# Down-projection schedule of the conv FFN: Strassen groups per half, interleaving of product and plain units, accumulator banks, and some tile paddings

A Trainium2 kernel in Tile, reviewed for correctness before it was run.

## The reference

~~~python
import math
import jax, jax.numpy as jnp
from jax import lax
import numpy as np
D_MODEL = 2048
BATCH = 1
SEQ = 256
DEPTH = 2
GRID_W = 64
N_MIXERS = 2
HEAD_DIM = 128
A_HEADS = 16
A_KV_HEADS = 4
ROPE_THETA = 10000.0
A_Q_BLOCK = 128
A_QKV_WIDTH = (A_HEADS + 2 * A_KV_HEADS) * HEAD_DIM
B_GROUPS = ((128, 1), (512, 4), (2048, 16))
B_HEADS_PER_GROUP = 8
B_Q_BLOCK = 64
B_WIDTH = len(B_GROUPS) * B_HEADS_PER_GROUP * HEAD_DIM
B_QKV_WIDTH = 3 * B_WIDTH
REL_BUCKETS = 32
REL_MAX_DISTANCE = 1024
D_FF = 5632
CONV_WIDTH = 3
EPS = 1e-6
NEG_INF = -1e30
N_A_LAYERS = (DEPTH + 1) // 2
N_B_LAYERS = DEPTH // 2
kernel_name = "hybrid_axial_gqa_dilated_convffn_encoder"
def rms_norm(x, gain):
    xf = x.astype(jnp.float32)
    y = xf * lax.rsqrt(jnp.mean(xf * xf, axis=-1, keepdims=True) + EPS) * gain.astype(jnp.float32)
    return y.astype(x.dtype)
def axial_rope(x):
    seq = x.shape[1]
    rows = seq // GRID_W
    row_ids = jnp.repeat(jnp.arange(rows, dtype=jnp.float32), GRID_W)
    col_ids = jnp.tile(jnp.arange(GRID_W, dtype=jnp.float32), rows)
    half = HEAD_DIM // 2
    quarter = half // 2
    inv_freq = ROPE_THETA ** (-jnp.arange(quarter, dtype=jnp.float32) / quarter)
    def rot(xs, pos):
        ang = pos[:, None] * inv_freq[None, :]
        cos = jnp.cos(ang)[None, :, None, :]
        sin = jnp.sin(ang)[None, :, None, :]
        x1, x2 = xs[..., :quarter], xs[..., quarter:]
        return jnp.concatenate([x1 * cos - x2 * sin, x2 * cos + x1 * sin], axis=-1)
    return jnp.concatenate([rot(x[..., :half], row_ids), rot(x[..., half:], col_ids)], axis=-1)
def mixer_a(h, w_qkv, w_o, q_gain, k_gain):
    b, s, _ = h.shape
    qkv = h @ w_qkv
    nq = A_HEADS * HEAD_DIM
    nk = A_KV_HEADS * HEAD_DIM
    q = qkv[..., :nq].reshape(b, s, A_HEADS, HEAD_DIM)
    k = qkv[..., nq:nq + nk].reshape(b, s, A_KV_HEADS, HEAD_DIM)
    v = qkv[..., nq + nk:].reshape(b, s, A_KV_HEADS, HEAD_DIM)
    q = axial_rope(rms_norm(q.astype(jnp.float32), q_gain)).astype(h.dtype)
    k = axial_rope(rms_norm(k.astype(jnp.float32), k_gain)).astype(h.dtype)
    grp = A_HEADS // A_KV_HEADS
    nblk = s // A_Q_BLOCK
    qb = q.reshape(b, nblk, A_Q_BLOCK, A_KV_HEADS, grp, HEAD_DIM).transpose(1, 0, 2, 3, 4, 5)
    scale = HEAD_DIM ** -0.5
    def attend(q_blk):
        logits = jnp.einsum('bqkgd,bskd->bkgqs', q_blk, k).astype(jnp.float32) * scale
        p = jax.nn.softmax(logits, axis=-1).astype(v.dtype)
        return jnp.einsum('bkgqs,bskd->bqkgd', p, v)
    o = lax.map(attend, qb)
    o = o.transpose(1, 0, 2, 3, 4, 5).reshape(b, s, nq)
    return o @ w_o
def t5_bucket(rel):
    nb = REL_BUCKETS // 2
    max_exact = nb // 2
    base = jnp.where(rel > 0, nb, 0)
    n = jnp.abs(rel)
    nf = jnp.maximum(n, 1).astype(jnp.float32)
    large = max_exact + (jnp.log(nf / max_exact) / math.log(REL_MAX_DISTANCE / max_exact)
                         * (nb - max_exact)).astype(jnp.int32)
    large = jnp.minimum(large, nb - 1)
    return base + jnp.where(n < max_exact, n, large)
def dilated_group(q, k, v, rel_bias_g, window, dilation):
    b, s, h, d = q.shape
    half_span = window // (2 * dilation)
    L = s // dilation
    nblk = -(-L // B_Q_BLOCK)
    Lp = nblk * B_Q_BLOCK
    kv_len = B_Q_BLOCK + 2 * half_span
    qs = q.reshape(b, L, dilation, h, d)
    ks = k.reshape(b, L, dilation, h, d)
    vs = v.reshape(b, L, dilation, h, d)
    qs = jnp.pad(qs, ((0, 0), (0, Lp - L), (0, 0), (0, 0), (0, 0)))
    pad_kv = ((0, 0), (half_span, Lp - L + half_span), (0, 0), (0, 0), (0, 0))
    ks = jnp.pad(ks, pad_kv)
    vs = jnp.pad(vs, pad_kv)
    blk_start = jnp.arange(nblk) * B_Q_BLOCK
    key_idx = blk_start[:, None] + jnp.arange(kv_len)[None, :]
    kb = ks[:, key_idx]
    vb = vs[:, key_idx]
    qb = qs.reshape(b, nblk, B_Q_BLOCK, dilation, h, d)
    rel = jnp.arange(kv_len)[None, :] - half_span - jnp.arange(B_Q_BLOCK)[:, None]
    bias = rel_bias_g[t5_bucket(rel * dilation)].astype(jnp.float32).transpose(2, 0, 1)
    key_pos = key_idx - half_span
    valid = (jnp.abs(rel) <= half_span)[None] & ((key_pos >= 0) & (key_pos < L))[:, None, :]
    scale = d ** -0.5
    logits = jnp.einsum('bnqchd,bnkchd->bnchqk', qb, kb).astype(jnp.float32) * scale + bias[None, None, None]
    logits = jnp.where(valid[None, :, None, None], logits, NEG_INF)
    m = jnp.max(logits, axis=-1, keepdims=True)
    p = jnp.exp(logits - m)
    l = jnp.sum(p, axis=-1, keepdims=True)
    o = jnp.einsum('bnchqk,bnkchd->bnqchd', p.astype(v.dtype), vb).astype(jnp.float32)
    l_t = l[..., 0].transpose(0, 1, 4, 2, 3)
    o = o / l_t[..., None]
    log_z = (m[..., 0] + jnp.log(l[..., 0])).transpose(0, 1, 4, 2, 3)
    o = o.reshape(b, Lp, dilation, h, d)[:, :L].reshape(b, s, h, d)
    log_z = log_z.reshape(b, Lp, dilation, h)[:, :L].reshape(b, s, h)
    return o, log_z
def mixer_b(h, w_qkv, w_o, rel_bias):
    b, s, _ = h.shape
    n_g = len(B_GROUPS)
    hg = B_HEADS_PER_GROUP
    qkv = (h @ w_qkv).reshape(b, s, n_g, 3, hg, HEAD_DIM)
    outs, log_zs = [], []
    for g, (window, dil) in enumerate(B_GROUPS):
        o, lz = dilated_group(qkv[:, :, g, 0], qkv[:, :, g, 1], qkv[:, :, g, 2],
                              rel_bias[:, g * hg:(g + 1) * hg], window, dil)
        outs.append(o)
        log_zs.append(lz)
    wts = jax.nn.softmax(jnp.stack(log_zs, axis=0), axis=0)
    y = jnp.concatenate([wts[g][..., None] * outs[g] for g in range(n_g)], axis=2)
    y = y.reshape(b, s, B_WIDTH).astype(h.dtype)
    return y @ w_o
def conv_ffn(h, w_up, conv_w, conv_b, w_down):
    u = h @ w_up
    c = u.shape[-1]
    pad = CONV_WIDTH // 2
    u = lax.conv_general_dilated(u, conv_w[:, None, :].astype(u.dtype), window_strides=(1,),
                                 padding=((pad, pad),), dimension_numbers=('NWC', 'WIO', 'NWC'),
                                 feature_group_count=c) + conv_b
    gate, val = jnp.split(u, 2, axis=-1)
    return (jax.nn.silu(gate) * val) @ w_down
def setup_inputs(seed: int = 0) -> dict:
    key = jax.random.key(seed)
    ks = jax.random.split(key, 16)
    f32 = jnp.float32
    nrm = lambda k, shape, sc: jax.random.normal(k, shape, f32) * sc
    return {
        "x": jax.random.normal(ks[0], (BATCH, SEQ, D_MODEL), f32),
        "a_w_qkv": nrm(ks[1], (N_A_LAYERS, D_MODEL, A_QKV_WIDTH), D_MODEL ** -0.5),
        "a_w_o": nrm(ks[2], (N_A_LAYERS, A_HEADS * HEAD_DIM, D_MODEL), (A_HEADS * HEAD_DIM) ** -0.5),
        "a_q_gain": 1.0 + nrm(ks[3], (N_A_LAYERS, HEAD_DIM), 0.02),
        "a_k_gain": 1.0 + nrm(ks[4], (N_A_LAYERS, HEAD_DIM), 0.02),
        "b_w_qkv": nrm(ks[5], (N_B_LAYERS, D_MODEL, B_QKV_WIDTH), D_MODEL ** -0.5),
        "b_w_o": nrm(ks[6], (N_B_LAYERS, B_WIDTH, D_MODEL), B_WIDTH ** -0.5),
        "rel_bias": nrm(ks[7], (REL_BUCKETS, len(B_GROUPS) * B_HEADS_PER_GROUP), 0.5),
        "mix_norm": 1.0 + nrm(ks[8], (DEPTH, D_MODEL), 0.02),
        "ffn_norm": 1.0 + nrm(ks[9], (DEPTH, D_MODEL), 0.02),
        "w_up": nrm(ks[10], (DEPTH, D_MODEL, 2 * D_FF), D_MODEL ** -0.5),
        "conv_w": nrm(ks[11], (DEPTH, CONV_WIDTH, 2 * D_FF), CONV_WIDTH ** -0.5),
        "conv_b": nrm(ks[12], (DEPTH, 2 * D_FF), 0.01),
        "w_down": nrm(ks[13], (DEPTH, D_FF, D_MODEL), D_FF ** -0.5),
        "final_norm": 1.0 + nrm(ks[14], (D_MODEL,), 0.02),
    }
def reference(x, a_w_qkv, a_w_o, a_q_gain, a_k_gain, b_w_qkv, b_w_o, rel_bias,
              mix_norm, ffn_norm, w_up, conv_w, conv_b, w_down, final_norm):
    h = x
    for i in range(DEPTH):
        hn = rms_norm(h, mix_norm[i])
        j = i // N_MIXERS
        if i % N_MIXERS == 0:
            h = h + mixer_a(hn, a_w_qkv[j], a_w_o[j], a_q_gain[j], a_k_gain[j])
        else:
            h = h + mixer_b(hn, b_w_qkv[j], b_w_o[j], rel_bias)
        h = h + conv_ffn(rms_norm(h, ffn_norm[i]), w_up[i], conv_w[i], conv_b[i], w_down[i])
    return rms_norm(h, final_norm)
_drawn_inputs = setup_inputs
def setup_inputs(seed=0):
    import zlib
    import numpy as np
    out = dict(_drawn_inputs(seed))
    spreads = {}
    factors = {'a_q_gain': 8.0,
     'a_k_gain': 8.0,
     'mix_norm': 8.0,
     'conv_b': 5.507,
     'final_norm': 21.625,
     'ffn_norm': 4.929,
     'rel_bias': 3.565}
    for name, (base, spread) in spreads.items():
        noise = np.random.default_rng([zlib.crc32(name.encode()), seed]).standard_normal(out[name].shape)
        drawn = base * np.exp(spread * noise) if base else spread * noise
        out[name] = __import__('jax').numpy.asarray(drawn.astype(out[name].dtype))
    for name, factor in factors.items():
        out[name] = (out[name] * factor).astype(out[name].dtype)
    return out
~~~

## The kernel before

This version passed the check below.

Parts that the change does not touch are left out, as marked.

~~~python
from contextlib import ExitStack
import concourse.bass as bass
import concourse.tile as tile
from concourse import mybir
from concourse._compat import with_exitstack
F32 = mybir.dt.float32
F32R = mybir.dt.float32r
AF = mybir.ActivationFunctionType
ALU = mybir.AluOpType
AX = mybir.AxisListType
P = 128
D = 2048
NT = 256
NKT = D // P
EPS = 1e-6
NPAIR = 11
NROW = 32 * NPAIR
HALVES = ((0, 6), (6, 11))
SCALE = 128.0 ** -0.5
NRAW, NHL = 6, 3
SKG = (0, 2)
MIX = (("P", 1), ("c", 0), ("P", 2), ("P", 5), ("c", 1), ("P", 3), ("P", 7), ("c", 2), ("P", 6), ("P", 4), ("c", 3))
AHEAD = 45
NWARM = 11
@with_exitstack
def tile_encoder(ctx: ExitStack, tc: tile.TileContext, x, xT, w_a, w_ao, q_gain, k_gain, w_b, w_bo,
                 rel_bias, gains, w_up, conv, w_down, final_norm, rope, ident_c, onehot, out):
    nc = tc.nc
    PS = bass.MemoryType.PSUM
    cpool = ctx.enter_context(tc.tile_pool(name="cpool", bufs=1))
    hpool = ctx.enter_context(tc.tile_pool(name="hpool", bufs=1))
    spool = ctx.enter_context(tc.tile_pool(name="spool", bufs=1))
    small = ctx.enter_context(tc.tile_pool(name="small", bufs=2))
    psp = ctx.enter_context(tc.tile_pool(name="psp", bufs=1, space=PS))
    dpool = ctx.enter_context(tc.tile_pool(name="dpool", bufs=1, space=bass.MemoryType.DRAM))
    ident = cpool.tile([P, P], F32, name="ident")
    gain = cpool.tile([P, 4, NKT], F32, name="gain")
    nhalf = cpool.tile([P, 8], F32, name="nhalf")
    act0 = cpool.tile([P, 8], F32, name="act0")
    nc.gpsimd.memset(nhalf, -0.5)
    ones = cpool.tile([P, P], F32, name="ones")
# ... lines 42 to 45 left out
    h = hpool.tile([P, 2, D], F32, name="h")
    uid = [0]
    def nm(s):
        uid[0] += 1
        return f"{s}_{uid[0]}"
    bank_at = [0, 0]
    def bank(i, name):
        return psp.tile([P, 512], F32, tag=f"b{i}", name=nm(name))
    def ps_tile():
        bank_at[1] = (bank_at[1] + 1) % 4
        return bank(4 + bank_at[1], "ps")
    turn = [0]
    def copy(o, i):
        turn[0] ^= 1
        if turn[0]:
            nc.scalar.activation(o, i, AF.Copy)
        else:
            nc.vector.tensor_copy(o, i)
    pending, spare = [], []
    def start(gen):
        if next(gen, StopIteration) is not StopIteration:
            pending.append(gen)
    def step():
        while pending:
            if next(pending[0], StopIteration) is not StopIteration:
                return
            pending.pop(0)
        if spare and next(spare[0], StopIteration) is StopIteration:
            spare.pop(0)
    def drain(keep=0):
        while len(pending) > keep:
            step()
    free_raw = list(range(NRAW))
    raw_tag = {}
    def new_raw():
        i = free_raw.pop(0)
        t = spool.tile([P, 2, 512], F32, tag=f"raw{i}", name=nm("raw"))
        raw_tag[id(t)] = i, t
        return t
    def done_raw(t):
        free_raw.append(raw_tag.pop(id(t))[0])
    hl_ring = [(spool, i) for i in range(NHL)]
    def new_hl():
        pool, i = hl_ring.pop(0)
        hl_ring.append((pool, i))
        return [pool.tile([P, 2, 512], F32R, tag=f"{t}{i}", name=nm(t)) for t in ("wh", "wl")]
# ... lines 92 to 99 left out
    def load_raw(w, n, kg, s):
        r = new_raw()
        nc.sync.dma_start(r.rearrange("p a c -> p (a c)"), w[n, kg][:, s * 1024:(s + 1) * 1024])
        return r
    def feed_T(acc, lhs, w, n, hh, kgs, first, last):
        rs = []
        for kg in kgs:
# ... lines 107 to 109 left out
            rs.append(rk)
        for i, kg in enumerate(kgs):
            wh, wl = (t.rearrange("p a c -> p (a c)").rearrange("p (k c) -> p k c", c=NT)
                      for t in split_raw(rs[i]))
            end = last and i == len(kgs) - 1
            order = [(kt, j) for kt in range(4) for j in range(2)]
            for kt, j in order:
                nc.tensor.matmul(acc[j], wh[:, kt, j * P:(j + 1) * P], lhs[4 * kg + kt][2],
                                 start=first and i == 0 and kt == 0, stop=False)
            for kt, j in sorted(order, key=lambda o: o[1]) if end else order:
                nc.tensor.matmul(acc[j][:, :NT], wl[:, kt, j * P:(j + 1) * P], lhs[4 * kg + kt][0],
                                 start=False, stop=end and kt == 3)
            step()
    def feed(accs, lhs, kg, wap, first, last, by_m=False, pieces=2, mid=None):
        raws = [new_raw(), new_raw()]
        for i in range(pieces):
# ... lines 126 to 128 left out
            nc.sync.dma_start(r[:, o:o + w], wap[:, i * w:(i + 1) * w])
            if mid is not None:
                mid(i)
        def mms(order):
# ... lines 133 to 140 left out
        for s in range(2):
            r = raws[s]
            if pieces == 4:
# ... lines 144 to 149 left out
                hls.append((wh, wl))
            else:
                hls.append(split_raw(r))
            if not by_m:
                mms([(m, kt) for kt in (2 * s, 2 * s + 1) for m in range(2)])
                step()
        if by_m:
            mms([(m, kt) for m in range(2) for kt in range(4)])
    def new_acc():
        bank_at[0] = (bank_at[0] + 2) % 4
        return [bank(bank_at[0] + m, "acc") for m in range(2)]
    def project(w, n, lhs, kgs, by_m=False):
        accs = new_acc()
        for i, kg in enumerate(kgs):
            end = i == len(kgs) - 1
            feed(accs, lhs, kg, w[n, kg], i == 0, end, by_m and end)
        return accs
    def project2(w, n0, n1, lhs, kgs, late, first_done, hook=None):
        a0, a1 = new_acc(), new_acc()
        early = len(kgs) - late
        for k, part in enumerate((range(early), range(early, len(kgs)))):
            if k == 1:
                drain()
            for accs, n in ((a0, n0), (a1, n1)):
                for i in part:
                    kg = kgs[i]
                    mid = hook and hook(n == n0, kg)
                    feed(accs, lhs, kg, w[n, kg], i == 0, i == len(kgs) - 1,
                         pieces=4 if hook and i < 2 else 2, mid=mid)
                if k == 1 and n == n0:
                    first_done(a0)
        return a1
    def project_pair(w, n0, n1, lhs, forms, units, late, early_done, n0_done):
        home = {1: "M1", 2: "C11", 3: "C12", 4: "C21", 5: "M5", 6: "M6", 7: "M7"}
        place = ("M1", "M5", "M6", "M7", "C11", "C21", "C12", "C22")
        acc = {k: bank((4, 5, 6, 7, 0, 1, 2, 3)[i], "acc") for i, k in enumerate(place)}
        def touched(u):
            return (home[u[2]],) if u[0] == "P" else (("C11", "C21"), ("C12", "C22"))[u[2] // 2]
        first, last = {}, {}
        for i, u in enumerate(units):
            for k in touched(u):
                first.setdefault(k, i)
                last[k] = i
        blocks = {}
        sums = {5: ("11", "12"), 7: ("12", "22"), 6: ("22", "11"), 4: ("21", "22")}
        def block(kg, b):
            if (kg, b) not in blocks:
                blocks[kg, b] = load_raw(w, (n0, n1)[int(b[1]) - 1], kg, int(b[0]) - 1)
            return blocks[kg, b]
        def prepare(u):
            kind, kg, p = u
            if kind == "P" and p in sums:
# ... lines 202 to 204 left out
                if p == 6:
                    done_raw(blocks.pop((kg, "11")))
                elif p == 4:
                    done_raw(blocks.pop((kg, "22")))
        last_s = max(i for i, u in enumerate(units) if u[0] == "P")
        for i, (kind, kg, p) in enumerate(units):
            if i == late:
                drain()
            if kind == "c":
                r = load_raw(w, (n0, n1)[p // 2], kg, p % 2)
            else:
                b = {1: "11", 2: "21", 3: "22", 5: "11", 7: "12", 6: "22", 4: "21"}[p]
                r = block(kg, b)
            if i + 1 < len(units):
                prepare(units[i + 1])
            wh, wl = split_raw(r, kind == "c" or p in (7, 4))
            if kind == "P" and p in (7, 4):
                blocks.pop((kg, b))
            todo = []
            if kind == "c":
                for j in range(2):
                    for m, k in enumerate(touched((kind, kg, p))):
                        todo.append((k, *at(lhs[4 * kg + 2 * (p % 2) + j], m), j))
            else:
                xh, xl = forms[kg][p]
                for j in range(2):
                    todo.append((home[p], xh[:, j * P:(j + 1) * P], xl[:, j * P:(j + 1) * P], j))
            fresh = {k for k in acc if first[k] == i}
            for k, xh, xl, j in todo:
                nc.tensor.matmul(acc[k], xh, wh[:, j, :], start=k in fresh, stop=False)
                fresh.discard(k)
                nc.tensor.matmul(acc[k], xl, wh[:, j, :], start=False, stop=False)
            todo.sort(key=lambda t: (t[0], t[3]))
            for k, xh, xl, j in todo:
                nc.tensor.matmul(acc[k], xh, wl[:, j, :], start=False, stop=last[k] == i and j == 1)
            if i == last_s:
                early_done(acc)
            if i == last["C21"]:
                n0_done(acc)
            step()
        return acc
    def split(hi, lo, src):
        if lo is None:
# ... lines 248 to 256 left out
    def at(e, m):
        return e[m] if isinstance(e, list) else tuple(t[:, m * P:(m + 1) * P] for t in e[:2])
    def mm3(o, lhsT, rhs, ls, rs, start, stop):
        (lh, ll), (rh, rl) = lhsT, rhs
# ... lines 261 to 266 left out
    def pair_tile(pool, shape, tag, bufs=1, whole=False):
        if whole:
            return pool.tile(shape, F32, tag=tag + "h", name=nm(tag), bufs=bufs), None
        return tuple(pool.tile(shape, F32R, tag=tag + c, name=nm(tag + c), bufs=bufs) for c in "hl")
    def new_hT(kt):
        t = hpool.tile([P, 2 * NT], F32R, tag=f"x{kt}", name=nm("xh"))
        return t[:, :NT], t[:, NT:], t
    def new_slot(kt):
        return (hpool.tile([P, NT], F32R, tag=f"ah{kt}", name=nm("ah")),
                hpool.tile([P, NT], F32R, tag=f"al{kt}", name=nm("al")))
    def new_slots(kts):
        return {kt: new_slot(kt) for kt in kts}
    def sumsq_cols(ss, n, junk):
        for m in range(2):
            nc.scalar.activation(junk(), h[:, m, n * 512:(n + 1) * 512], AF.Square,
                                 accum_out=ss[:, m, n:n + 1])
    def block_T(o, s, b, g):
# ... lines 284 to 286 left out
    def late_transpose(hT, n, g, pool, tag):
# ... lines 288 to 291 left out
        if n < 3:
            t = pool.tile([P, 4, NT], F32, tag=tag, name=nm("tT"))
# ... lines 294 to 313 left out
    def rsqrt_mean(dst, ss, n):
        w = ss.shape[-1]
        ms = small.tile([P, w], F32, tag="ms", name=nm("ms"))
        nc.vector.tensor_scalar(ms, ss, 1.0 / n, EPS, op0=ALU.mult, op1=ALU.add)
        nc.gpsimd.tensor_tensor(dst, ms, nhalf[:, :w], ALU.pow)
    warm = spool.tile([P, 2, 512], F32R, tag="wl0", name="warm")
# ... lines 320 to 323 left out
    def finish_rstd(ss):
        tot = small.tile([P, 2], F32, tag="tot", name=nm("tot"))
        nc.vector.tensor_reduce(tot, ss, axis=AX.X, op=ALU.add)
        rstd = small.tile([P, 2], F32, tag="rstd", name=nm("rstd"))
# ... lines 328 to 333 left out
    def new_ss():
        return small.tile([P, 2, 4], F32, tag="ss", name=nm("ss"))
    def junk_of(pool):
        return lambda: pool.tile([P, 512], F32, tag="junk", name=nm("junk"))
    def bcast_rstd(rbc, rstd, pool, more):
        dg = pool.tile([P, 2, P], F32, name=nm("dg"))
# ... lines 340 to 346 left out
    def ffn(l, hT, ss_in, g_next, last, side=None):
        with tc.tile_pool(name=nm("fpool"), bufs=1) as fp:
            junk = junk_of(fp)
            rstd = finish_rstd(ss_in)
            part = small.tile([P, 2], F32, tag="part", name=nm("part"), bufs=1)
            hTn, ss = {}, new_ss()
            fin = []
            cr = fp.tile([P, 3, P], F32, name=nm("cr"))
            rows = conv[l].rearrange("b o (r c) -> (b o r) c", c=P)
            nc.gpsimd.dma_start(cr[:, 0:2, :], rows[0:2 * P].rearrange("(a p) c -> p a c", p=P))
            nc.gpsimd.dma_start(cr[:NROW - 2 * P, 2, :], rows[2 * P:NROW])
            cw = fp.tile([P, NROW], F32, name=nm("cw"))
            def taps():
                t = ps_tile()
                for a in range(3):
                    w = min(P, NROW - a * P)
                    nc.tensor.transpose(t[:, a * P:a * P + w], cr[:w, a, :], ident[:w, :w])
                nc.vector.tensor_copy(cw, t[:, :NROW])
            def tap(n, j, i):
                k = 16 * n + 4 * (0, 2, 1, 3)[i] + j
                return cw[:, k:k + 1]
            us = [fp.tile([P, 2, 258], F32, name=nm("u")) for _ in range(3)]
            for u in us:
                nc.gpsimd.memset(u[:, :, P:P + 1], 0.0)
            rbc = fp.tile([P, NT], F32, name=nm("rbc"))
            rb4 = rbc.rearrange("p (m t) -> p m t", m=2)[:, None].to_broadcast([P, 2, 2, P])
            start(bcast_rstd(rbc, rstd, fp, taps))
            def halves(v):
                return v.rearrange("p (m t) -> p m t", m=2)
            def up_post(acc, n, hh, c, after=None):
                u = us.pop(0)
                us.append(u)
                k0 = 2 * hh
                yield
                v = fp.tile([P, 2, NT], F32, tag="v", name=nm("v"), bufs=2)
                for j in range(2):
                    nc.scalar.activation(v[:, j], acc[j][:, NT:], AF.Copy)
                    nc.vector.tensor_tensor(v[:, j], acc[j][:, :NT], v[:, j], ALU.add)
                o = u.rearrange("p j (m t) -> p j m t", m=2)[:, :, :, :P]
                nc.vector.tensor_tensor(o, v.rearrange("p j (m t) -> p j m t", m=2), rb4, ALU.mult)
# ... lines 387 to 396 left out
                if after is None:
                    nc.scalar.activation(c, c, AF.Silu)
                else:
                    yield from after()
            def glu(cg, cv, slots, k0):
                nc.gpsimd.tensor_tensor(cv, cg, cv, ALU.mult)
                yield
                for j in range(2):
                    split(*slots[k0 + j], cv[:, j, :])
            kept = {}
            def glu_forms(cg, cv, fm, hh):
# ... lines 408 to 412 left out
                def tmp():
                    return fp.tile([P, 2, P], F32, tag="st", name=nm("st"), bufs=3)
                if hh == 0:
# ... lines 416 to 423 left out
                    return
                c0 = kept.pop(0)
                s1, s2, s4 = tmp(), tmp(), tmp()
                nc.vector.tensor_tensor(s1, cv[:, :, P:], c0[:, :, P:], ALU.subtract)
                put(2, cv[:, :, :P])
                nc.vector.scalar_tensor_tensor(s2, s1, -1.0, c0[:, :, :P], ALU.mult, ALU.subtract)
                yield
                put(5, s1)
                put(4, cv[:, :, P:])
                nc.vector.tensor_tensor(s4, cv[:, :, :P], s2, ALU.add)
                yield
                put(6, s2)
                put(3, s4)
            kgs = list(range(4))
            for hf, (p0, p1) in enumerate(HALVES):
                slots, forms = {}, {}
                tags = iter([(hpool, k) for k in range(24)] + [(fp, k) for k in range(24, 30)])
                def new_form():
                    pool, k = next(tags)
                    return tuple(pool.tile([P, NT], F32R, tag=f"a{c}{k}", name=nm("a" + c)) for c in "hl")
                for p in range(p0, p1):
                    if p - p0 in SKG:
                        fm = forms[p - p0] = {f: new_form() for f in (1, 7, 2, 5, 4, 6, 3) + (0,) * hf}
                        if hf:
                            for kt in range(4):
                                slots[4 * (p - p0) + kt] = [
                                    tuple(t[:, kt % 2 * P:(kt % 2 + 1) * P] for t in fm[f])
                                    for f in ((1, 0), (2, 4))[kt // 2]]
                    else:
                        slots.update({4 * (p - p0) + j: new_form() for j in range(4)})
                    for hh in range(2):
                        cg = fp.tile([P, 2, NT], F32, tag="cg", name=nm("cg"), bufs=2)
                        cv = fp.tile([P, 2, NT], F32, tag="cv", name=nm("cv"), bufs=2)
                        def after(cg=cg, cv=cv, slots=slots, forms=forms, kg=p - p0, hh=hh):
                            if kg in forms:
                                return glu_forms(cg, cv, forms[kg], hh)
                            return glu(cg, cv, slots, 4 * kg + 2 * hh)
                        ga, va = new_acc(), new_acc()
                        parts = ([0, 1], [2], [3]) if p == 0 and hh == 0 else ([0, 1], [2, 3])
                        if len(parts) == 3:
                            for k, kk in enumerate(parts):
                                if k == 2:
                                    drain()
# ... lines 467 to 469 left out
                                feed_T(va, hT, w_up[l], NPAIR + p, hh, kk, k == 0, k == 2)
                        else:
                            for k, kk in enumerate(parts):
                                feed_T(ga, hT, w_up[l], p, hh, kk, k == 0, k == 1)
                            start(up_post(ga, p, hh, cg))
                            for k, kk in enumerate(parts):
                                feed_T(va, hT, w_up[l], NPAIR + p, hh, kk, k == 0, k == 1)
                        start(up_post(va, NPAIR + p, hh, cv, after))
                    if p == 1 and side is not None:
                        spare.append(side(fp))
                def done(accs, n):
                    if hf == 1 and last:
                        for m in range(2):
                            cols = slice(n * 512, (n + 1) * 512)
                            hs = h[:, m, cols]
                            nc.vector.tensor_tensor(hs, accs[m], hs, ALU.add)
                            if n < 3:
                                nc.scalar.activation(junk(), hs, AF.Square, accum_out=ss[:, m, n:n + 1])
                                nc.gpsimd.tensor_tensor(hs, hs, fin[n], ALU.mult)
                            else:
                                nc.vector.scalar_tensor_tensor(junk(), hs, 1.0, hs, ALU.mult, ALU.mult,
                                                               accum_out=ss[:, m, n:n + 1])
                                finish(m)
# ... lines 493 to 496 left out
                    add_residual(accs, n)
                    if hf == 1:
                        sumsq_cols(ss, n, junk)
                        start(late_transpose(hTn, n, g_next, fp, "tT"))
                def finish(m):
                    ms = small.tile([P, 1], F32, tag="ms", name=nm("ms"))
                    nc.vector.tensor_scalar(ms, ss[:, m, 3:4], 1.0 / D, part[:, m:m + 1],
                                            op0=ALU.mult, op1=ALU.add)
                    r = small.tile([P, 1], F32, tag="rstd", name=nm("rstd"))
                    nc.gpsimd.tensor_tensor(r, ms, nhalf[:, :1], ALU.pow)
                    for n in (3, 0, 1, 2):
# ... lines 508 to 510 left out
                                                           ALU.mult, ALU.mult)
                        elif n == 0 or m == 0:
                            nc.scalar.activation(hs, hs, AF.Copy, scale=r)
                        else:
                            nc.vector.tensor_scalar(hs, hs, r, None, op0=ALU.mult)
                        eng = nc.scalar if m == 1 and n % 2 == 0 else nc.sync
                        eng.dma_start(out.rearrange("(p m) c -> m p c", m=2)[m, :, n * 512:(n + 1) * 512], hs)
                np_ = p1 - p0
                drain(1)
                wd = w_down[l][:, p0:p1]
                if last and hf == 1:
                    for n in range(4):
                        f = hpool.tile([P, 512], F32, tag=f"x{n}", name=nm("fin"))
                        nc.gpsimd.dma_start(f, final_norm[n * 512:(n + 1) * 512].partition_broadcast(P))
                        fin.append(f)
                ckg = [k for k in range(np_) if k not in SKG]
                units = []
                for k in SKG:
                    c = ckg.pop(0)
                    units += [("c", c, u[1]) if u[0] == "c" else ("P", k, u[1]) for u in MIX]
                units += [("c", c, i) for c in ckg for i in range(4)]
                hl_ring.insert(0, (fp, 9))
                def hcol(m, n):
                    return h[:, m, n * 512:(n + 1) * 512]
                def combine(acc, n0, n1):
                    u, v = (fp.tile([P, 512], F32, tag="v", name=nm("cu"), bufs=2) for _ in range(2))
                    nc.scalar.activation(u, acc["M1"], AF.Copy)
                    nc.vector.tensor_tensor(hcol(0, n0), acc["M1"], hcol(0, n0), ALU.add)
                    yield
                    nc.vector.tensor_tensor(u, acc["M6"], u, ALU.add)
                    nc.vector.tensor_tensor(v, acc["M5"], u, ALU.add)
                    yield
                    nc.vector.tensor_tensor(u, acc["M7"], u, ALU.add)
                    nc.vector.tensor_tensor(hcol(0, n1), hcol(0, n1), v, ALU.subtract)
                    yield
                    nc.vector.tensor_tensor(hcol(1, n0), hcol(1, n0), u, ALU.add)
                    yield
                    nc.vector.tensor_tensor(u, acc["M5"], u, ALU.add)
                    nc.vector.tensor_tensor(hcol(1, n1), hcol(1, n1), u, ALU.subtract)
                def pair(n0, n1, late):
                    acc = project_pair(wd, n0, n1, slots, forms, units, len(units) - 4 if late else None,
                                       lambda a: start(combine(a, n0, n1)),
                                       lambda a: done((a["C11"], a["C21"]), n0))
                    done((acc["C12"], acc["C22"]), n1)
                pair(0, 1, True)
                if hf == 0:
                    pair(2, 3, False)
                else:
                    seq = [k for k in range(np_)]
                    for n in (2, 3):
                        done(project(wd, n, slots, seq, last and hf == 1 and n == 3), n)
                hl_ring.remove((fp, 9))
            assert not spare
        return hTn, ss
    def out_proj(w, slots, kgs, late, g_next, junk, pool, tag):
        hTn, ss = {}, new_ss()
        def done(accs, n):
            add_residual(accs, n)
            sumsq_cols(ss, n, junk)
            start(late_transpose(hTn, n, g_next, pool, tag))
        done(project2(w, 0, 1, slots, kgs, late, lambda a: done(a, 0)), 1)
        for n in (2, 3):
            done(project(w, n, slots, kgs), n)
        return hTn, ss
    def evac_scaled(pool, accs, rstd, bufs=2):
        o = pool.tile([P, 2, 512], F32, tag="stg", name=nm("stg"), bufs=bufs)
# ... lines 577 to 579 left out
    def evac_split(pool, accs, rstd, whole=False):
        hi, lo = pair_tile(pool, [P, 2, 512], "v", 1, whole)
        for m in range(2):
            split_scaled(hi[:, m, :], lo if lo is None else lo[:, m, :], accs[m], rstd[:, m:m + 1])
        return hi, lo
    def heads_T(o, s):
# ... lines 586 to 596 left out
    def heads_T_dve(o, s, pool, tag):
        hi, lo = o
        t = hi if lo is None else pool.tile([P, 4, NT], F32, tag=tag, name=nm("tT"))
        for b in range(4):
            if b:
                yield
            for g in range(4):
                block_T(t, s, b, g)
        if lo is not None:
            split(hi, lo, t)
    def mixer_a():
        with tc.tile_pool(name="apool", bufs=1) as ap:
            junk = junk_of(ap)
            hT, ss_in = {}, new_ss()
            kgs = list(range(4))
            rp = ap.tile([P, 2, 2, P], F32, name="rp")
            gbs = [ap.tile([P, P], F32, name=f"gb{i}") for i in range(2)]
            tabs = {}
            rstd = []
            def tables():
                nc.sync.dma_start(rp, rope)
                for (nme, g), gb in zip((("k", k_gain), ("q", q_gain)), gbs):
                    nc.sync.dma_start(gb, g.partition_broadcast(P))
                    ct = ap.tile([P, 2, P], F32, name="ct_" + nme)
                    st = ap.tile([P, 2, P], F32, name="st_" + nme)
# ... lines 622 to 629 left out
            def load_xT(n):
                xt = ap.tile([P, 4, NT], F32, tag=("qTh", "qTl", "vh", "vl")[n], name=nm("xt"))
# ... lines 632 to 648 left out
            def load_x(n):
                nc.sync.dma_start(h[:, :, n * 512:(n + 1) * 512],
                                  x[:, n * 512:(n + 1) * 512].rearrange("(p m) c -> p m c", m=2))
                sumsq_cols(ss_in, n, junk)
            def hook(first_block, kg):
                if first_block and kg < 3:
# ... lines 655 to 666 left out
            def qk_post(accs, which):
                s = evac_scaled(ap, accs, rstd[0], 1)
                ct, st = tabs[which]
                ssq = small.tile([P, 8], F32, tag="ssq", name=nm("ssq"))
                r = small.tile([P, 8], F32, tag="rqk", name=nm("rqk"), bufs=3)
                ro = ap.tile([P, 2, 512], F32, tag="ro", name=nm("ro"))
                t2 = ap.tile([P, 2, 512], F32, tag="t2", name=nm("t2"))
                sq = ap.tile([P, 2, 512], F32, tag="sq", name=nm("sq"))
# ... lines 675 to 687 left out
                return ro, r
            slots = new_slots(range(16))
            kT = pair_tile(ap, [P, 4, NT], "kT")
            def k_gen(accs):
# ... lines 692 to 703 left out
            def attend(g, accs):
# ... lines 705 to 714 left out
                for k in range(6):
                    yield
                    if k < 4:
# ... lines 718 to 722 left out
                        mx = small.tile([P, 2], F32, tag="mx", name=nm("mx"), bufs=3)
# ... lines 724 to 726 left out
                        pr = ap.tile([P, 2, NT], F32, tag="pr", name=nm("pr"), bufs=2)
                        l = small.tile([P, 2], F32, tag="l", name=nm("l"), bufs=3)
# ... lines 729 to 736 left out
                    if 1 <= k < 5:
                        i = k - 1
                        pr = prs.pop(i)
                        t = ps_tile()
                        for m in range(2):
# ... lines 742 to 746 left out
                    if k >= 2:
                        i = k - 2
                        pT = pTs.pop(i)
                        if i % 2 == 0:
                            ot = ps_tile()
                        j = i % 2
                        for kt in range(2):
                            mm3(ot[:, j * NT:(j + 1) * NT], v, pT,
                                (slice(None), kt, slice(g * P, (g + 1) * P)),
                                (slice(None), slice(kt * NT, (kt + 1) * NT)), kt == 0, kt == 1)
                        hi, lo = slots[4 * g + i]
                        split(hi, lo, ot[:, j * NT:(j + 1) * NT])
            for g in range(4):
                start(attend(g, project(w_a, g, hT, kgs)))
            return out_proj(w_ao, slots, kgs, 1, 1, junk, ap, "sq")
    scr0 = dpool.tile([8, P, 512], F32, name="scr0")
    scr1 = dpool.tile([16, P, 256], F32, name="scr1")
    def bias_lines(lp):
        if True:
            oh = lp.tile([P, 1024], F32, tag="wh9", name="oh")
            nc.gpsimd.dma_start(oh, onehot)
            rb = lp.tile([P, 24], F32, name="rb")
            nc.gpsimd.memset(rb, 0.0)
            nc.gpsimd.memset(rb[32:33, :], -1e30)
            nc.gpsimd.dma_start(rb[:32, :], rel_bias)
            lh = lp.tile([P, 24, 32], F32, tag="wl9", name="lh")
            nc.vector.tensor_copy(lh, rb[:, :, None].to_broadcast([P, 24, 32]))
            for b in range(6):
                for _ in range(2):
                    yield
                c0, w = ((0, 512), (512, 256), (768, 256))[b // 2]
                t = ps_tile()
                nc.tensor.matmul(t[:, :w], lh[:, 4 * b:4 * b + 4, :].rearrange("p a r -> p (a r)"),
                                 oh[:, c0:c0 + w], start=True, stop=True)
                ln = lp.tile([P, 512], F32, tag="junk", name=nm("ln"))
                nc.vector.tensor_copy(ln[:, :w], t[:, :w])
                dst = scr0[4 * b:4 * b + 4] if b < 2 else scr1[4 * (b - 2):4 * (b - 2) + 4]
                for i in range(4):
                    nc.sync.dma_start(dst[:, 32 * i:32 * i + 32, :], ln[:, :w])
    def mixer_b(hT, ss_in):
        with tc.tile_pool(name="bpool", bufs=1) as bp:
            junk = junk_of(bp)
            rstd = finish_rstd(ss_in)
            slots = {}
            kgs = list(range(4))
            bt0 = bp.tile([P, 4, 2, NT], F32, name="bt0")
            btg = [bp.tile([P, 4, P], F32, name=f"btg{g}") for g in range(2)]
            def biases(hf, g):
                if g == 0:
                    for m in range(2):
                        for b in range(2):
                            rho, sig = divmod(255 + b - m, 2)
                            src = bass.AP(tensor=scr0.tensor,
                                          offset=scr0.offset + 4 * hf * P * 512 + sig * 256 + rho,
                                          ap=[[511, P], [P * 512, 4], [1, P]])
                            nc.gpsimd.dma_start(bt0[:, :, m, b * P:(b + 1) * P], src)
                    return [bt0[:, i] for i in range(4)]
                bt = btg[g - 1]
                src = bass.AP(tensor=scr1.tensor,
                              offset=scr1.offset + ((g - 1) * 8 + 4 * hf) * P * 256 + 127,
                              ap=[[255, P], [P * 256, 4], [1, P]])
                nc.gpsimd.dma_start(bt, src)
                return [bt[:, i] for i in range(4)]
            allp = slice(None)
            for hf in range(2):
                nmx = small.tile([P, 3, 8], F32, tag="nmx", name=nm("nmx"))
                lsum = small.tile([P, 3, 8], F32, tag="lsum", name=nm("lsum"))
                nmv = nmx.rearrange("p g (m a) -> p g m a", m=2)
                probs = []
                e = small.tile([P, 3, 8], F32, tag="e", name=nm("e"))
# ... lines 817 to 821 left out
                def s_gen(g, accs, kT, bts, nmx=nmx, lsum=lsum, nmv=nmv, probs=probs, e=e):
# ... lines 823 to 827 left out
                    W = NT if g == 0 else P
                    for i in range(4):
                        yield
                        s = ps_tile()
                        for m in range(2):
                            ks_ = (allp, i) if g == 0 else (allp, i, slice(m * P, (m + 1) * P))
                            mm3(s[:, m * W:(m + 1) * W], qT, kT, (allp, i, slice(m * P, (m + 1) * P)), ks_,
                                True, True)
                        lg = bp.tile([P, 2, NT], F32, tag="lg", name=nm("lg"), bufs=2)
                        lgv = lg[:, :, :W]
                        b = bts[i] if g == 0 else bts[i][:, None, :].to_broadcast([P, 2, P])
                        nc.vector.scalar_tensor_tensor(lgv, s[:, :2 * W].rearrange("p (m c) -> p m c", m=2),
                                                       SCALE, b, ALU.mult, ALU.add)
                        nc.vector.tensor_reduce(nmv[:, g, :, i], lgv, axis=AX.X, op=ALU.max, negate=True)
                        sl = (2 * g + 1) * 4 + i
                        if g == 0:
                            pr = [hpool.tile([P, NT], F32, tag=f"a{c}{sl}", name=nm("pr")) for c in "hl"]
                        else:
                            pt = hpool.tile([P, NT], F32, tag=f"ah{sl}", name=nm("pr"))
# ... lines 847 to 854 left out
                    mn = small.tile([P, 8], F32, tag="mn", name=nm("mn"))
# ... lines 856 to 863 left out
                    nc.vector.tensor_tensor(e, e, mn[:, None, :].to_broadcast([P, 3, 8]), ALU.mult)
                def v_gen(g, accs, hf=hf, probs=probs, e=e):
                    v = evac_split(bp, accs, rstd, g > 0)
                    pTs = {}
                    yield
                    for k in range(5):
                        yield
                        if k < 4:
# ... lines 872 to 874 left out
                            for m in range(2):
                                c = 4 * m + i
                                nc.vector.tensor_scalar(pr[m], pr[m], e[:, g, c:c + 1], None, op0=ALU.mult)
                                for kt in range(2 if g == 0 else 1):
                                    nc.tensor.transpose(t[:, kt * NT + m * P:kt * NT + (m + 1) * P],
                                                        pr[m][:, kt * P:(kt + 1) * P], ident)
                            pT = pTs[i] = pair_tile(bp, [P, 2 * NT], "pT", 2, g > 0)
                            n = 2 * NT if g == 0 else NT
                            split(pT[0][:, :n], pT[1] if pT[1] is None else pT[1][:, :n], t[:, :n])
                        if k >= 1:
                            i = k - 1
                            j = i % 2
                            pT = pTs.pop(i)
                            if j == 0:
                                o = ps_tile()
                            for kt in range(2):
                                vs = (allp, kt, slice(i * P, (i + 1) * P))
                                if g == 0:
                                    mm3(o[:, j * NT:(j + 1) * NT], v, pT, vs,
                                        (allp, slice(kt * NT, (kt + 1) * NT)), kt == 0, kt == 1)
                                else:
                                    mm3(o[:, j * NT + kt * P:j * NT + (kt + 1) * P], v, pT, vs,
                                        (allp, slice(kt * P, (kt + 1) * P)), True, True)
# ... lines 898 to 947 left out
def kernel(**inputs):
# ... lines 949 to 979 left out
    for name, v in ins:
        v = np.ascontiguousarray(v)
        arrays[f"in_{name}_dram"] = v
        args.append(nc.dram_tensor(f"in_{name}_dram", v.shape, mybir.dt.from_np(v.dtype), kind="ExternalInput").ap())
    args.append(nc.dram_tensor("out_0_dram", (NT, D), F32, kind="ExternalOutput").ap())
# ... lines 985 to 989 left out
~~~

## The change

The down projection mixes Strassen-Winograd products ("P" units) with plain blocks ("c" units) for a pair of output column blocks. The change picks the Strassen groups per half, two in the first half and one in the second. It spreads the products evenly between plain units so that weight preparation and splitting overlap with matmuls. The drain of pending work moves to the first unit that needs the last channel group, and C accumulators start on the banks used longest ago. The `u` and `rb` tiles are padded, and the bias lines get a double-buffered tile of their own.

~~~diff
--- before.py
+++ after.py
@@ -17,10 +17,10 @@
 NROW = 32 * NPAIR
 HALVES = ((0, 6), (6, 11))
 SCALE = 128.0 ** -0.5
 NRAW, NHL = 6, 3
-SKG = (0, 2)
-MIX = (("P", 1), ("c", 0), ("P", 2), ("P", 5), ("c", 1), ("P", 3), ("P", 7), ("c", 2), ("P", 6), ("P", 4), ("c", 3))
+SKG = ((0, 2), (0,))
+ORDER = (1, 2, 5, 3, 7, 6, 4)
 AHEAD = 45
 NWARM = 11
 @with_exitstack
 def tile_encoder(ctx: ExitStack, tc: tile.TileContext, x, xT, w_a, w_ao, q_gain, k_gain, w_b, w_bo,
@@ -181,9 +181,10 @@
         return a1
     def project_pair(w, n0, n1, lhs, forms, units, late, early_done, n0_done):
         home = {1: "M1", 2: "C11", 3: "C12", 4: "C21", 5: "M5", 6: "M6", 7: "M7"}
         place = ("M1", "M5", "M6", "M7", "C11", "C21", "C12", "C22")
-        acc = {k: bank((4, 5, 6, 7, 0, 1, 2, 3)[i], "acc") for i, k in enumerate(place)}
+        b = bank_at[0]
+        acc = {k: bank((4, 5, 6, 7, 2 - b, 3 - b, b, b + 1)[i], "acc") for i, k in enumerate(place)}
         def touched(u):
             return (home[u[2]],) if u[0] == "P" else (("C11", "C21"), ("C12", "C22"))[u[2] // 2]
         first, last = {}, {}
         for i, u in enumerate(units):
@@ -364,9 +365,9 @@
                 nc.vector.tensor_copy(cw, t[:, :NROW])
             def tap(n, j, i):
                 k = 16 * n + 4 * (0, 2, 1, 3)[i] + j
                 return cw[:, k:k + 1]
-            us = [fp.tile([P, 2, 258], F32, name=nm("u")) for _ in range(3)]
+            us = [fp.tile([P, 528], F32, name=nm("u"))[:, :516].rearrange("p (j c) -> p j c", j=2) for _ in range(3)]
             for u in us:
                 nc.gpsimd.memset(u[:, :, P:P + 1], 0.0)
             rbc = fp.tile([P, NT], F32, name=nm("rbc"))
             rb4 = rbc.rearrange("p (m t) -> p m t", m=2)[:, None].to_broadcast([P, 2, 2, P])
@@ -441,9 +442,9 @@
                 def new_form():
                     pool, k = next(tags)
                     return tuple(pool.tile([P, NT], F32R, tag=f"a{c}{k}", name=nm("a" + c)) for c in "hl")
                 for p in range(p0, p1):
-                    if p - p0 in SKG:
+                    if p - p0 in SKG[hf]:
                         fm = forms[p - p0] = {f: new_form() for f in (1, 7, 2, 5, 4, 6, 3) + (0,) * hf}
                         if hf:
                             for kt in range(4):
                                 slots[4 * (p - p0) + kt] = [
@@ -522,14 +523,16 @@
                     for n in range(4):
                         f = hpool.tile([P, 512], F32, tag=f"x{n}", name=nm("fin"))
                         nc.gpsimd.dma_start(f, final_norm[n * 512:(n + 1) * 512].partition_broadcast(P))
                         fin.append(f)
-                ckg = [k for k in range(np_) if k not in SKG]
-                units = []
-                for k in SKG:
-                    c = ckg.pop(0)
-                    units += [("c", c, u[1]) if u[0] == "c" else ("P", k, u[1]) for u in MIX]
-                units += [("c", c, i) for c in ckg for i in range(4)]
+                cs = [("c", k, i) for k in range(np_) if k not in SKG[hf] for i in range(4)]
+                ps = [("P", k, p) for k in SKG[hf] for p in ORDER]
+                per = (len(cs) - 1) // len(ps)
+                units = [cs.pop(0)]
+                for u in ps:
+                    units += [u] + [cs.pop(0) for _ in range(per)]
+                units += cs
+                late_at = next(i for i, u in enumerate(units) if u[1] == np_ - 1)
                 hl_ring.insert(0, (fp, 9))
                 def hcol(m, n):
                     return h[:, m, n * 512:(n + 1) * 512]
                 def combine(acc, n0, n1):
@@ -547,9 +550,9 @@
                     yield
                     nc.vector.tensor_tensor(u, acc["M5"], u, ALU.add)
                     nc.vector.tensor_tensor(hcol(1, n1), hcol(1, n1), u, ALU.subtract)
                 def pair(n0, n1, late):
-                    acc = project_pair(wd, n0, n1, slots, forms, units, len(units) - 4 if late else None,
+                    acc = project_pair(wd, n0, n1, slots, forms, units, late_at if late else None,
                                        lambda a: start(combine(a, n0, n1)),
                                        lambda a: done((a["C11"], a["C21"]), n0))
                     done((acc["C12"], acc["C22"]), n1)
                 pair(0, 1, True)
@@ -764,9 +767,9 @@
     def bias_lines(lp):
         if True:
             oh = lp.tile([P, 1024], F32, tag="wh9", name="oh")
             nc.gpsimd.dma_start(oh, onehot)
-            rb = lp.tile([P, 24], F32, name="rb")
+            rb = lp.tile([P, 32], F32, name="rb")[:, :24]
             nc.gpsimd.memset(rb, 0.0)
             nc.gpsimd.memset(rb[32:33, :], -1e30)
             nc.gpsimd.dma_start(rb[:32, :], rel_bias)
             lh = lp.tile([P, 24, 32], F32, tag="wl9", name="lh")
@@ -777,9 +780,9 @@
                 c0, w = ((0, 512), (512, 256), (768, 256))[b // 2]
                 t = ps_tile()
                 nc.tensor.matmul(t[:, :w], lh[:, 4 * b:4 * b + 4, :].rearrange("p a r -> p (a r)"),
                                  oh[:, c0:c0 + w], start=True, stop=True)
-                ln = lp.tile([P, 512], F32, tag="junk", name=nm("ln"))
+                ln = lp.tile([P, 512], F32, tag="ln", name=nm("ln"), bufs=2)
                 nc.vector.tensor_copy(ln[:, :w], t[:, :w])
                 dst = scr0[4 * b:4 * b + 4] if b < 2 else scr1[4 * (b - 2):4 * (b - 2) + 4]
                 for i in range(4):
                     nc.sync.dma_start(dst[:, 32 * i:32 * i + 32, :], ln[:, :w])
~~~

## The check

The check is the build for the chip, then a run in the instruction-level simulator with its race detector on. The run must end, and the outputs must be finite and agree with the reference within bounds. The ways it can end:

A. it passes
B. a data race: two accesses to the same memory (SBUF, PSUM or DRAM) that nothing orders, a PSUM bank conflict among them
C. a semaphore race: a wait that different increments can meet, or an increment or clear that is not ordered with a wait and can change what the wait sees
D. deadlock or hang: instructions wait on each other for ever, whether the build finds the cycle, the simulator stops, or the run times out
E. NaN or inf turns up in an output or on the way
F. wrong values: finite, but they differ from the reference by more than the check allows
G. a read of memory that was never written or still holds another tile's data, or an access out of bounds
H. the build refuses the kernel: no space, an operand or instruction that the hardware rules do not allow, or a check of the builder such as low-precision accumulation
I. the chip stops the program with an error

## The review, before the run

**Unit lists.**
- First half: `cs` has 16 entries and `ps` 14, so `per = 15 // 14 = 1`, giving 30 units. `cs[j]` sits at 2j for j up to 14, `cs[15]` at 29, and the last P at 27.
- Second half: 16 and 7, so `per = 15 // 7 = 2`, giving 23 units. P number g sits at 1+3g, so the last P (product 4) is at 19. Group 4's plain units are at 18, 20, 21 and 22.
- `late_at` is 24 and 18. No earlier unit reads the last group's slots, so the operands exist in time.

**Order of the residual updates (least trusted).** `combine` is a generator of five segments. `hcol(1, n0)` receives `u` only in the fourth. `early_done` starts it at `last_s`, and each `step()` advances it by one segment.

In the old second half, `last_s` was 20, the drain came at 26−4 = 22, and C21 was last touched at 23. The drain therefore finished `combine` before `n0_done`.

In the new second half:
- i=18: `drain()` runs before `combine` exists.
- i=19: `start(combine)` runs segment 1, which adds M1 to `hcol(0, n0)`. The closing `step()` runs segment 2, which only forms `u` and `v`.
- i=20: this is `("c", 4, 1)`, the last toucher of C21. `n0_done(acc)` runs before that unit's `step()`.
- Segments 3, 4 and 5 follow at the steps of i=20, 21 and 22.

So `done(..., 0)` runs while `h[:, 1, 0:512]` still lacks M1+M6+M7. In layer 0, `sumsq_cols(ss, n, junk)` squares that incomplete block, so rstd for the odd tokens is wrong.

In the last layer it is worse. `done` squares `hs`, then multiplies it in place by `fin[n]`, the final gain (about 21.6). Segment 4 adds `u` afterwards, without the gain. The odd tokens' first 512 columns then lose most of one channel group's contribution out of eleven, far above rounding error. Their sum of squares is wrong too, which affects whole rows.

Tile orders these accesses exactly as traced, so no race is reported. The values stay finite.

The first half is safe: C21 and `last_s` both fall at 27, but there `done` only adds, and additions commute. Block n1 is also safe: segment 5 runs at the step of i=22, before `done(..., n1)`.

**Checked and found safe.**
- Banks: `bank_at[0]` is 0 or 2, so `2-b, 3-b, b, b+1` is a permutation of 0..3, and M keeps 4..7. The next `new_acc` takes the C11/C21 banks, which are released first.
- Accumulation flags: `first`, `last` and `fresh` are recomputed from the new list. Each accumulator gets one start, and a stop on its last matmul.
- Raw buffers: at most four weight blocks are live plus one plain block, against `NRAW = 6`. `ORDER` keeps the old product order, so the in-place sums still see 11, 12, 22 and 21 in the right state. P3 splits 22 before `prepare` of P6 changes it.
- Form tags: 14+16 = 30 in the first half and 8+16 = 24 in the second, against 30 available.
- Slots for n=2,3: group 0's slots are built from forms 1, 0, 2 and 4. Group 2 now has ordinary slots.
- `us` is a view of 516 of 528 columns, and the same gap column is zeroed. `rb[:, :24]` is fully written by the memset. The bias lines no longer share `junk`.
- Space: the change adds about 4.2 KiB per partition (mostly the two `ln` slots). A rough sum of visible tiles is about 204 KiB against the roughly 208 KiB usable per the Trainium skill's SBUF page. This is tight, with some tiles not shown.

**Chances.** A 6%, B 1%, C 0.5%, D 3%, E 0.5%, F 83%, G 1%, H 4.5%, I 0.5%.

Forecast: F.

## The result

The version gave wrong values.

~~~text
output 0 (1, 256, 2048): relative error 9.988e-02 (under 2e-2 is asked for); farthest at (0, 21, 310): 35.196285247802734 for 3.552096366882324
~~~

## The repair

A later version passed the same check. Against the failing version:

~~~diff
--- before.py
+++ after.py
@@ -520,19 +520,19 @@
                 drain(1)
                 wd = w_down[l][:, p0:p1]
                 if last and hf == 1:
                     for n in range(4):
                         f = hpool.tile([P, 512], F32, tag=f"x{n}", name=nm("fin"))
                         nc.gpsimd.dma_start(f, final_norm[n * 512:(n + 1) * 512].partition_broadcast(P))
                         fin.append(f)
                 cs = [("c", k, i) for k in range(np_) if k not in SKG[hf] for i in range(4)]
                 ps = [("P", k, p) for k in SKG[hf] for p in ORDER]
-                per = (len(cs) - 1) // len(ps)
+                per = max((len(cs) - 4) // len(ps), 1)
                 units = [cs.pop(0)]
                 for u in ps:
                     units += [u] + [cs.pop(0) for _ in range(per)]
                 units += cs
                 late_at = next(i for i, u in enumerate(units) if u[1] == np_ - 1)
                 hl_ring.insert(0, (fp, 9))
                 def hcol(m, n):
                     return h[:, m, n * 512:(n + 1) * 512]
                 def combine(acc, n0, n1):
@@ -544,23 +544,33 @@
                     nc.vector.tensor_tensor(v, acc["M5"], u, ALU.add)
                     yield
                     nc.vector.tensor_tensor(u, acc["M7"], u, ALU.add)
                     nc.vector.tensor_tensor(hcol(0, n1), hcol(0, n1), v, ALU.subtract)
                     yield
                     nc.vector.tensor_tensor(hcol(1, n0), hcol(1, n0), u, ALU.add)
                     yield
                     nc.vector.tensor_tensor(u, acc["M5"], u, ALU.add)
                     nc.vector.tensor_tensor(hcol(1, n1), hcol(1, n1), u, ALU.subtract)
+                    combined.append((n0, n1))
+                def finished(n0, n1):
+                    while (n0, n1) not in combined:
+                        step()
+                def first_half(a, n0, n1):
+                    if hf == 1:
+                        finished(n0, n1)
+                    done((a["C11"], a["C21"]), n0)
                 def pair(n0, n1, late):
                     acc = project_pair(wd, n0, n1, slots, forms, units, late_at if late else None,
                                        lambda a: start(combine(a, n0, n1)),
-                                       lambda a: done((a["C11"], a["C21"]), n0))
+                                       lambda a: first_half(a, n0, n1))
                     done((acc["C12"], acc["C22"]), n1)
+                    finished(n0, n1)
+                combined = []
                 pair(0, 1, True)
                 if hf == 0:
                     pair(2, 3, False)
                 else:
                     seq = [k for k in range(np_)]
                     for n in (2, 3):
                         done(project(wd, n, slots, seq, last and hf == 1 and n == 3), n)
                 hl_ring.remove((fp, 9))
             assert not spare
~~~

## Which parts matter

Each of these was run through the same check:

- only the part of the repair at lines 529 to 529 (from `per = (len(cs) - 1) // len(ps)`) of the failing version: passed the check

## Why

**The fault.** The new unit list for the second half places the last product too close to the last use of C21, and after the only `drain()`. `combine` is a generator. Its fourth segment is the first to add the products to the odd tokens' block: `nc.vector.tensor_tensor(hcol(1, n0), hcol(1, n0), u, ALU.add)`, where `u` is M1+M6+M7. `done` for `n0` treats that block as final, but the loop in `project_pair` did not make it wait for `combine`.

**Counts in the failing version, second half.** `np_` is 5 and `SKG[1]` is `(0,)`, so `cs` has 16 entries and `ps` has 7. `per = (len(cs) - 1) // len(ps)` gives 15 // 7 = 2. Product number g stands at 1 + 3g, so the last is at 19. The plain units of group 4 stand at 18, 20, 21 and 22.

- i=18 is `late_at`: `drain()` runs, and `combine` does not yet exist.
- i=19 is `last_s`: `start(combine(...))` runs segment 1, and the closing `step()` runs segment 2.
- i=20 is `("c", 4, 1)`, the last unit on C21: `n0_done(acc)` runs before that unit's `step()`.
- The steps of i=20, 21 and 22 run segments 3, 4 and 5.

In the version before, the last product was at 20, the drain at 22 and the last C21 unit at 23. The drain therefore finished `combine` in time.

**How the message comes about.** In the last layer, `done` adds C11 and C21, squares the block, and runs `nc.gpsimd.tensor_tensor(hs, hs, fin[n], ALU.mult)`. Segment 4 then adds `u` without the final gain. The sum of squares for the odd tokens also lacks `u`, so the factor `r` of those rows is wrong in all columns. In layer 0, `sumsq_cols` likewise squares the incomplete block.

The output is stored as `"(p m) c -> m p c"` with m=2. Token 21 is p=10, m=1, and column 310 lies in block 0. That is the block segment 4 writes too late. All values are finite, and the dependencies follow the order in which the code issues the instructions, so no race is reported.

**The repair.** The run of parts decides: the line `per = max((len(cs) - 4) // len(ps), 1)` alone passed.

- In the second half it gives 12 // 7 = 1. Products stand at 1 + 2g, the last at 13. Group 4's units are at 19 to 22, so `late_at` is 19 and C21 is last used at 20. `combine` starts at 13, and the drain at 19 finishes it at the latest, before `n0_done`.
- In the first half, 12 // 14 = 0 becomes 1, which is the old value. That half had no fault of this kind: `done` only adds there, and the additions commute.

This line corrects the order of the arithmetic; it does not merely silence the check. It leaves the dependency implicit, however. It works because several steps and a drain fall between the last product and the last C21 unit.

The other lines (`combined`, `finished`, `first_half`) make the dependency explicit. In the second half, `first_half` steps until `combine` is done before it calls `done`. Traced on the failing schedule, it would run the missing segments at i=20 and should cure the fault by itself; this was not run. `finished` after the pair finishes any segments left over. For this failure it changes nothing once `first_half` is there.

**Not settled.** The result does not show how much of the 9.988e-02 comes from layer 0 and how much from the last layer. The body of `late_transpose` is left out, so whether its first segment also read the incomplete block is open.

## On a chip

Yes, a chip would give the wrong numbers as well: the square and the gain multiply come before the late add in the program itself, and correct synchronisation preserves that order. This rests on the code; no chip run is shown.

## The review in hindsight

The review named the fault and its letter. The deciding step was to put three positions side by side for the second half: `drain()` at 18, `combine` started at 19, `n0_done(acc)` at 20. It then compared them with 22, 20 and 23 in the version before. It also saw that an addition which commutes in the first half no longer does once `done` squares and scales in place. That predicted the odd tokens and the first 512 columns, where token 21, column 310 lies.

One statement on size was looser than the code allows: "lose most of one channel group's contribution". What misses the gain is `u`, which is M1+M6+M7. The rest of the group's result sits in the C21 bank and is added in time. Winograd partial sums can cancel against each other, so the loss need not be bounded by the group's contribution. This did not affect the forecast.

## What to carry to other kernels

When work is spread over generators that a loop advances one step per trip, a change to the trip list can also change which updates are complete at each callback. For each list, count where the generator starts, where a full drain falls, and where the first consumer that needs the finished value runs. An add that moves past other adds to the same block leaves the sum the same apart from rounding; one that moves past a square or an in-place scale does not. Check every read and write in between. Where accesses are ordered as the code issues them, a race detector does not report such a mistake; look for it in the code and in the comparison with the reference.
